# A change to a kernel

A Trainium2 kernel in Tile. Each change is traced through the code before it is run; then its result is given, and at the end why.

## The inputs

From the reference program:

~~~python
D_MODEL = 1024
BATCH = 1
SEQ = 512
DEPTH = 2
GRID_W = 64
CTX_LEN = 256
N_BRANCH = 4
BRANCH_W = 512
Q_BLOCK = 128
ROPE_THETA = 10000.0
NEG_INF = -1e30
LN_EPS = 1e-5
RMS_EPS = 1e-6
MLA_HEADS = 8
MLA_Q_RANK = 256
MLA_KV_RANK = 128
MLA_NOPE = 64
MLA_ROPE = 32
MLA_V = 64
MLA_SCALE = (MLA_NOPE + MLA_ROPE) ** -0.5
RWKV_HEADS = 8
RWKV_HEAD = 64
RWKV_W = RWKV_HEADS * RWKV_HEAD
RWKV_W_LORA = 64
RWKV_A_LORA = 64
RWKV_G_LORA = 128
RWKV_GN_EPS = 64e-5
GQA_HEADS = 8
GQA_KV_HEADS = 2
GQA_HEAD = 64
GQA_SCALE = GQA_HEAD ** -0.5
WIN_HEADS = 8
WIN_KV_HEADS = 2
WIN_HEAD = 64
WINDOW = 128
WIN_SCALE = WIN_HEAD ** -0.5
PEER_HEADS = 8
PEER_N_KEYS = 128
PEER_EXPERTS = PEER_N_KEYS * PEER_N_KEYS
PEER_TOPK = 16
PEER_DQ = 128
PEER_BLOCK = 128
DEEPNORM_ALPHA = (2 * DEPTH) ** 0.25
DEEPNORM_BETA = (8 * DEPTH) ** -0.25
MLA_IN = MLA_Q_RANK + MLA_KV_RANK + MLA_ROPE
RWKV_IN = 3 * RWKV_W + 2 * RWKV_W_LORA + 2 * RWKV_A_LORA + RWKV_G_LORA
GATE_IN = N_BRANCH * D_MODEL
~~~

The reference program's inputs, by name, type and shape:

~~~text
x: float32 [1, 512, 1024]
c: float32 [1, 1024]
ctx: float32 [1, 256, 1024]
c_ctx: float32 [1024]
ada_w: float32 [2, 1024, 6144]
ada_b: float32 [2, 6144]
w_in: float32 [2, 1024, 7968]
mla_q_norm: float32 [2, 256]
mla_kv_norm: float32 [2, 128]
mla_w_uq: float32 [2, 256, 768]
mla_w_ukv: float32 [2, 128, 1024]
rwkv_mu: float32 [2, 2, 1920]
rwkv_w0: float32 [2, 2, 512]
rwkv_w2: float32 [2, 2, 64, 512]
rwkv_a0: float32 [2, 2, 512]
rwkv_a2: float32 [2, 2, 64, 512]
rwkv_g2: float32 [2, 128, 512]
rwkv_k_k: float32 [2, 512]
rwkv_k_a: float32 [2, 512]
rwkv_r_k: float32 [2, 8, 64]
rwkv_ln_g: float32 [2, 512]
rwkv_ln_b: float32 [2, 512]
gqa_q_norm: float32 [2, 64]
gqa_k_norm: float32 [2, 64]
win_sink: float32 [2, 8]
w_branch: float32 [2, 4, 512, 1024]
w_out: float32 [2, 1024, 1024]
ln1_g: float32 [2, 1024]
ln1_b: float32 [2, 1024]
peer_wq: float32 [2, 1024, 1024]
peer_keys: float32 [2, 8, 2, 128, 64]
peer_u: float32 [2, 16384, 1024]
peer_v: float32 [2, 16384, 1024]
ln2_g: float32 [2, 1024]
ln2_b: float32 [2, 1024]
~~~

## The kernel

This version passes the check below. Parts that the changes do not touch are left out, as marked.

~~~python
import math
from contextlib import ExitStack
import concourse.bass as bass
import concourse.tile as tile
from concourse import mybir
from concourse._compat import with_exitstack
F32 = mybir.dt.float32
F32R = mybir.dt.float32r
BF = mybir.dt.bfloat16
U32 = mybir.dt.uint32
AF = mybir.ActivationFunctionType
OP = mybir.AluOpType
AX = mybir.AxisListType
PSUM = bass.MemoryType.PSUM
DRAM = bass.MemoryType.DRAM
P = 128
D = 1024
DC = 8
TL = 512
TC = 256
T = TL + TC
# ... lines 22 to 32 left out
NE = 128
GT = 32
GATHER = (1, 1)
LAG = 24
# ... lines 37 to 41 left out
C_ID, C_ONE, C_IND, C_GMF, C_GMB, C_WMP, C_WMN, C_IOTA, C_SMF = [i * 128 for i in range(9)]
# ... lines 43 to 52 left out
def tile_backbone(ctx: ExitStack, tc: tile.TileContext, I, out, taps=None, upto=99):
    nc = tc.nc
    sy, ac, ve, gp, pe = nc.sync, nc.scalar, nc.vector, nc.gpsimd, nc.tensor
    cnt = [0]
    def nm(s):
        cnt[0] += 1
        return f"{s}_{cnt[0]}"
# ... lines 60 to 64 left out
        if taps is not None and name in taps:
# ... lines 66 to 83 left out
    iota = cst[:, C_IOTA:C_IOTA + P]
# ... lines 85 to 115 left out
    gdr = dram.tile([24, P, NE, GT], F32, name="gdr")
    ascr = dram.tile([NE, P, T], F32, name="ascr")
# ... lines 118 to 124 left out
    def split(pool, src, shape, tag, bufs=None, heng=None, leng=None):
        kw = {} if bufs is None else {"bufs": bufs}
        H = pool.tile(shape, F32R, name=nm(tag + "H"), tag=tag + "H", **kw)
        L = pool.tile(shape, F32R, name=nm(tag + "L"), tag=tag + "L", **kw)
        splitH(heng or ac, H, src)
        (leng or ve).tensor_tensor(L, src, H.bitcast(F32), op=OP.subtract)
        return H, L
    def mm_acc(outs, lhs, rhs, nk):
        for k in range(nk):
            lH, lL = lhs(k)
            rH, rL = rhs(k)
            for a, (lw, rw) in enumerate(((lH, rH), (lH, rL), (lL, rH))):
                for o, lo, hi in outs:
                    pe.matmul(o, lw, rw[:, lo:hi], start=(k == 0 and a == 0), stop=(k == nk - 1 and a == 2))
    def c3(x):
        return x.rearrange("p (c t) -> p c t", t=CH)
    def tr(o, i, n=P):
        pe.transpose(o, i, ident[:n, :n])
    wp = ctx.enter_context(tp(name="wp", bufs=2))
    def view(t, shape):
        if len(shape) == 2:
            return t[:, :shape[1]]
        return t[:, :shape[1] * shape[2]].rearrange("p (a b) -> p a b", b=shape[2])
    def wraw(src, shape, ring=None, bufs=None):
        raw = view((ring or wp).tile([P, 1024], F32, name=nm("wr"), tag="wr", bufs=bufs), shape)
# ... lines 150 to 152 left out
    def wtile(src, shape, pool=None, ring=None):
        pool = pool or wp
        raw = wraw(src, shape, ring)
        H = view(pool.tile([P, 1024], F32R, name=nm("wH"), tag="wH"), shape)
        L = view(pool.tile([P, 1024], F32R, name=nm("wL"), tag="wL"), shape)
        with tc.high_priority():
            ac.copy(H, raw)
            lsplit[0] = ve.tensor_tensor(L, raw, H.bitcast(F32), op=OP.subtract)
        return H, L
    lsplit = [None]
    sc32 = cons.tile([P, DC, 32], F32, name="sc32")
    ve.memset(sc32, 0.0)
    def ada_round(l, r, ps, sb, ring=None):
# ... lines 166 to 176 left out
        pt = ps.tile([P, 512], F32, name="pl")
# ... lines 178 to 191 left out
        ps = es.enter_context(tp(name="adaps", bufs=2, space=PSUM))
# ... lines 193 to 200 left out
        sl, sc = ExitStack(), ExitStack()
        pl = sl.enter_context(tp(name=f"xlat{l}", bufs=1, side="right"))
        pc = sc.enter_context(tp(name=f"xctx{l}", bufs=1, side="right"))
        return sl, sc, [[p.tile([P, DC, n], F32R, name=nm("X")) for _ in range(2)] for p, n in ((pl, TL), (pc, TC))]
    xlat, xctx, X = xtiles(0)
    for l in range(DEPTH):
        last = l == DEPTH - 1
        TN = TL if last else T
        NB = TN // P
        src_x = I["xc"] if l == 0 else xscr
        (XLH, XLL), (XCH, XCL) = X
        with xlat:
            T3B = 12
            with xctx, ExitStack() as e1:
# ... lines 215 to 244 left out
                with ExitStack() as er:
# ... lines 246 to 259 left out
                    def feature(f, m):
                        W = wload(I["w_rwkv"][l, f], [P, DC, P])
                        pw = psw.tile([P, 1024], F32, name="pw")
# ... lines 263 to 277 left out
                        pw = psw.tile([P, 1024], F32, name="pw")
# ... lines 279 to 353 left out
                        pb = psw.tile([P, 1024], F32, name="pw")
# ... lines 355 to 360 left out
                        pv = psw.tile([P, 1024], F32, name="pw")
# ... lines 362 to 373 left out
                    for hp in range(4):
# ... lines 375 to 384 left out
                        late = [lambda v=v, hp=hp: values(hp, v), prepare(hp, r, k, v, kk, rt)]
# ... lines 386 to 424 left out
                def rope(dst, x, b, nh, hd):
# ... lines 426 to 432 left out
                    t4 = t2.rearrange("p h (i two) -> p h i two", two=2)
# ... lines 434 to 437 left out
                def latent(nat):
                    st = s1.tile([P, 6, 2], F32, name="mst")
# ... lines 440 to 464 left out
                def heads(br, nat):
                    ac.dma_start(vscr[br], nat[:, :, 640:768])
                    if br == 0:
                        st = s1.tile([P, 6, 10], F32, name="gst")
# ... lines 469 to 487 left out
                        pw = psw.tile([P, 1024], F32, name="pw")
# ... lines 489 to 497 left out
                def gate_chunk(f, lat, cx, pp, dst):
                    W = wload(I["w_gate"][l, f], [P, DC, P])
                    pw = pp.tile([P, 1024], F32, name="pw")
# ... lines 501 to 529 left out
            with ExitStack() as e2:
                rw = e2.enter_context(tp(name=f"rw{l}", bufs=1))
                psw = e2.enter_context(tp(name=f"s2w{l}", bufs=2, space=PSUM))
                psg = e2.enter_context(tp(name=f"s2g{l}", bufs=1, space=PSUM))
# ... lines 534 to 538 left out
                NDb = rw.tile([P, 32, 32], F32, name="ND")
# ... lines 540 to 548 left out
                class Halves:
# ... lines 550 to 555 left out
                    def load(self, rows, src, first):
                        t = self.t[(0 if first else 1) ^ self.d][rows]
                        if self.d:
                            sy.dma_start(t, src(6, 12) if first else src(0, 6))
                        elif first:
                            sy.dma_start(t[:, 0:4], src(8, 12))
                            sy.dma_start(t[:, 4:6], src(0, 2))
                        else:
                            sy.dma_start(t, src(2, 8))
# ... lines 565 to 576 left out
                def rwkv_pair(hp, loaded):
                    AR, BK, UV = loaded
                    PCs = [pcs[:, hp, d, :] for d in range(2)]
                    X = rw.tile([P, 32, 32], F32, name=nm("X"), tag="X", bufs=1)
# ... lines 581 to 583 left out
                    for d in range(2):
                        for q in (range(3), (2, 1, 0))[d]:
                            pg = psw.tile([P, 1024], F32, name="pw")
# ... lines 587 to 599 left out
                    W = rw.tile([P, 32, 32], F32, name=nm("W"), tag="W", bufs=1)
# ... lines 601 to 636 left out
                    pz = psw.tile([P, 1024], F32, name="pw")
# ... lines 638 to 646 left out
                    po = psw.tile([P, 1024], F32, name="pw")
# ... lines 648 to 659 left out
                    for s in range(NCH):
# ... lines 661 to 663 left out
                        pt = psg.tile([P, 512], F32, name="pg")
# ... lines 665 to 671 left out
                            p0s = psw.tile([P, 2, 512], F32, name="pw", tag="pw")
# ... lines 673 to 678 left out
                        pu = psc.tile([P, 512], F32, name="pc")
# ... lines 680 to 704 left out
                            py = psw.tile([P, 2, 512], F32, name="pw", tag="pw")
# ... lines 706 to 727 left out
                    nb = NB
# ... lines 729 to 742 left out
                    pt = psw.tile([P, 1024], F32, name="pw")
# ... lines 744 to 750 left out
                    pg2 = psw.tile([P, 1024], F32, name="pw")
# ... lines 752 to 756 left out
                def gate_lat(f):
                    H, L = wtile(I["w_gate"][l, f], [P, DC, P])
# ... lines 759 to 781 left out
        LH = [(0, TN // 2), (TN // 2, TN)]
        def dh(n):
            return [(0, 256), (256, n)] if n > 512 else [(0, n)]
        def mean_mm(pm, z, c, lo, hi):
            pe.matmul(pm[:, :hi - lo], ones, z[:, c, lo:hi], start=(c == 0), stop=(c == DC - 1))
        def fold(pool, go, bo, m, kshift, kscale):
            G2 = pool.tile([P, DC, 2], F32, name=nm("G2"), tag="G2")
            B2 = pool.tile([P, DC, 2], F32, name=nm("B2"), tag="B2")
            sc = m[:, kscale * 8:kscale * 8 + 8, :]
# ... lines 791 to 794 left out
        def layer_norm(pool, psv, pm, z, lo, hi, go, bo, dst, GB=None, dests=None, nat=None):
            n = hi - lo
            nb = n // P
# ... lines 798 to 808 left out
            st = pool.tile([P, 8], F32, name=nm("lnst"), tag="lnst", bufs=2)[:, :2 * nb]
# ... lines 810 to 816 left out
            for c in range(DC):
                zc = z[:, c, lo:hi]
                ve.tensor_tensor(zc, zc, pr[:, :n], op=OP.mult)
                if GB is not None:
                    h = lt("hx")
                    for a, b, s in segs(lo, hi):
                        H, L = dests(c, a, b, s)
# ... lines 824 to 828 left out
                    if nat is not None:
                        for b0, t in nat:
                            if lo <= b0 < hi:
                                pt = psv.tile([P, 512], F32, name="pv")
# ... lines 833 to 836 left out
        def gather(rows, tab, ix):
            gp.indirect_dma_start(out=rows, out_offset=None, in_=tab,
                                  in_offset=bass.IndirectOffsetOnAxis(ap=ix, axis=0))
        NY = GATHER[l]
        ND = NB - NY
        TD = ND * P
        NG = TD // GT
        with ExitStack() as ep:
            bigp = ep.enter_context(tp(name=f"big{l}", bufs=1))
            gat = ep.enter_context(tp(name=f"gat{l}", bufs=1))
            def big():
                return bigp.tile([P, DC * TN], F32, name=nm("big"), tag="big")
            gix = [gat.tile([P, P], U32, name=f"gix{y}") for y in range(NY)]
            gcw = [gat.tile([P, P], F32, name=f"gcw{y}") for y in range(NY)]
            hn = [gat.tile([P, D], F32, name=f"hn{y}") for y in range(NY)]
            acc = big().rearrange("p (c t) -> p c t", c=DC)
            with ExitStack() as e3:
# ... lines 854 to 860 left out
                def merge(i, first, Y, ps=None):
                    YH, YL = Y
                    for dp in range(DC // 2):
                        H, L = wtile(I["w_branch"][l, i, dp], [P, 8, P])
# ... lines 865 to 881 left out
                def attend(pool, q, kx, vx, scale, h, o, o0, ranges, masks, sink):
# ... lines 883 to 885 left out
                    S = psw.tile([P, 1024], F32, name="pw")
# ... lines 887 to 904 left out
                    pt = pool.tile([P, T], F32, name=nm("pt"), tag="pt", bufs=3)
# ... lines 906 to 920 left out
                def branch(bi, pool, qget, kget, vget, scale, window, sinks):
                    YH, YL = ytiles()
                    for hp in range(4):
                        for lo, hi, s in streams_l:
                            o = pso.tile([P, 512], F32, name="po")
                            for b in range(lo // P, hi // P):
                                for h in (2 * hp, 2 * hp + 1):
# ... lines 928 to 930 left out
                                    elif window:
# ... lines 932 to 934 left out
                                        if b > 0:
                                            masks.append((512 - nl, wmp))
                                        if b < 3:
                                            masks.append((512 - P, wmn))
                                    else:
                                        rg = [(0, 0, TL), (512, TL, TC)]
                                    attend(pool, qget(h, b), kget(h), vget(h), scale, h, o, b * P - lo, rg, masks,
                                           None if sinks is None else sinks[:, h:h + 1])
                            ac.copy(YH[:, hp, lo:hi], o[:, :hi - lo])
                            ve.tensor_tensor(YL[:, hp, lo:hi], o[:, :hi - lo], YH[:, hp, lo:hi].bitcast(F32),
                                             op=OP.subtract)
                    if taps is not None and f"y{bi}{l}" in taps:
                        tap(f"y{bi}{l}", YH.bitcast(F32))
                    return YH, YL
                yraw = yp.tile([P, 4, TN], F32, name=nm("yraw"), tag="YH")
                YB = ytiles()
                for hp in range(4):
                    ac.dma_start(yraw[:, hp, :], ybscr[:, hp, :TN])
                    ac.copy(YB[0][:, hp, :], yraw[:, hp, :])
                    ve.tensor_tensor(YB[1][:, hp, :], yraw[:, hp, :], YB[0][:, hp, :].bitcast(F32), op=OP.subtract)
                with ExitStack() as em:
                    ml = em.enter_context(tp(name=f"ml{l}", bufs=1))
                    qT = ml.tile([P, 8, TN], F32, name="qT")
                    kT = ml.tile([P, 8, T], F32, name="kT")
                    vm = ml.tile([P, 6, 512], F32, name="vm")
                    with ExitStack() as em2:
# ... lines 961 to 965 left out
                        sy.dma_start(dT, mlascr)
                        sy.dma_start(uq, I["w_uq"][l].rearrange("(c p) n -> p c n", p=P))
                        sy.dma_start(ukv, I["w_ukv"][l])
                        sy.dma_start(kr, krscr)
                        for b in range(6):
                            ts = slice(b * P, (b + 1) * P)
                            for nme in ("q", "k") if b < NB else ("k",):
                                pw = psw.tile([P, 1024], F32, name="pw")
                                x = m2.tile([P, 8, 96], F32, name=nm("xqk"), tag="xqk", bufs=2)
                                if nme == "q":
# ... lines 976 to 980 left out
                                    if b < 4:
                                        ac.copy(x[:, :, :64], p3[:, :, :64])
# ... lines 983 to 987 left out
                                        ve.tensor_tensor(t1, p3[:, :, 64:], cos.unsqueeze(1).to_broadcast([P, 8, 32]),
                                                         op=OP.mult)
                                        x4 = p3[:, :, 64:].rearrange("p h (i two) -> p h i two", two=2)
                                        t4 = t2.rearrange("p h (i two) -> p h i two", two=2)
                                        for j in range(2):
                                            ve.tensor_tensor(t4[:, :, :, j], x4[:, :, :, 1 - j],
                                                             sin[:, :, j].unsqueeze(1).to_broadcast([P, 8, 16]),
                                                             op=OP.mult)
                                        ve.tensor_tensor(x[:, :, 64:], t1, t2, op=OP.add)
                                    else:
                                        ac.copy(x, p3)
                                else:
# ... lines 1000 to 1002 left out
                                    ac.copy(x[:, :, :64], p3[:, :, :64])
                                    gp.tensor_copy(x[:, :, 64:], kr[:, b:b + 1, :].to_broadcast([P, 8, 32]))
                                    ve.tensor_copy(vm[:, b, :].rearrange("p (h d) -> p h d", d=64), p3[:, :, 64:])
                                dst = qT if nme == "q" else kT
                                for h0 in (0, 4):
                                    pt = pst.tile([P, 512], F32, name="ptp")
                                    for j in range(4):
                                        tr(pt[:96, j * P:(j + 1) * P], x[:, h0 + j, :])
                                    ac.copy(dst[:96, h0:h0 + 4, ts], pt[:96].rearrange("p (j t) -> p j t", t=P))
# ... lines 1012 to 1015 left out
                with ExitStack() as em:
                    at = em.enter_context(tp(name=f"at2{l}", bufs=1))
                    prev, pi = YA, 0
                    for br in range(2):
                        gq = em.enter_context(tp(name=f"gq{br}{l}", bufs=1))
                        qg = gq.tile([P, 4, TN], F32, name="qg")
                        kg = gq.tile([P, 2, T], F32, name="kg")
                        vg = gq.tile([P, 6, P], F32, name="vg")
                        sy.dma_start(qg, qscr[br][:, :, :TN])
                        sy.dma_start(kg, kscr[br])
                        sy.dma_start(vg, vscr[br])
# ... lines 1027 to 1038 left out
            ring = ep.enter_context(tp(name=f"ring{l}", bufs=4))
            with ExitStack() as eh:
                hp_ = eh.enter_context(tp(name=f"hp{l}", bufs=1, side="right"))
                HH = hp_.tile([P, DC, TN], F32R, name="HH")
                HL = hp_.tile([P, DC, TN], F32R, name="HL")
                with ExitStack() as e4:
# ... lines 1045 to 1049 left out
                    AH = o4.tile([P, DC, TN], F32R, name="AH")
                    AL = o4.tile([P, DC, TN], F32R, name="AL")
                    z = acc
                    for dc in range(DC):
                        ac.copy(AH[:, dc, :], acc[:, dc, :])
                        ve.tensor_tensor(AL[:, dc, :], acc[:, dc, :], AH[:, dc, :].bitcast(F32), op=OP.subtract)
                    gth = o4.tile([P, DC, 2], F32, name="gth")
                    ve.tensor_scalar(gth, mods[l][:, 16:24, :], 0.5 / ALPHA, None, op0=OP.mult)
                    GB = fold(o4, V_LN1G, V_LN1B, mods[l], 3, 4)
                    for lo, hi in LH:
                        pm = psm.tile([P, 512], F32, name="pm")
                        for dc in range(DC):
                            H, L = wtile(I["w_out"][l, dc], [P, DC, P])
                            xr = o4.tile([P, TN // 2], F32, name=nm("xr"), tag="xr", bufs=3)
                            ac.dma_start(xr, src_x[:, dc, lo:hi])
                            pw = psw.tile([P, 512], F32, name="pw")
                            mm_acc([(pw[:, :hi - lo], lo, hi)],
                                   lambda k: (H[:, k, :], L[:, k, :]), lambda k: (AH[:, k, :], AL[:, k, :]), DC)
                            for a, b, s in segs(lo, hi):
                                ve.scalar_tensor_tensor(z[:, dc, a:b], pw[:, a - lo:b - lo], gth[:, dc, s:s + 1],
                                                        xr[:, a - lo:b - lo], op0=OP.mult, op1=OP.add)
                            mean_mm(pm, z, dc, lo, hi)
                        layer_norm(o4, psv, pm, z, lo, hi, V_LN1G, V_LN1B, xmscr, GB,
                                   lambda c, a, b, s: (HH[:, c, a:b], HL[:, c, a:b]),
                                   [((ND + y) * P, hn[y]) for y in range(NY)])
                tap(f"xm{l}", xmscr[:, :, :TN])
                if upto < 6:
                    return
                with ExitStack() as e5:
                    t5 = e5.enter_context(tp(name=f"t5{l}", bufs=1))
                    u5 = e5.enter_context(tp(name=f"u5{l}", bufs=1))
                    x5 = e5.enter_context(tp(name=f"x5{l}", bufs=1))
                    psu = e5.enter_context(tp(name=f"t5u{l}", bufs=4, space=PSUM))
                    pss = e5.enter_context(tp(name=f"t5s{l}", bufs=2, space=PSUM))
                    psg = e5.enter_context(tp(name=f"t5g{l}", bufs=2, space=PSUM))
                    V16 = t5.tile([P, NB, 8, 2, 16], F32, name="V16")
# ... lines 1086 to 1119 stand in the diff
                        ve.tensor_tensor(cand[:, :, 16:72].rearrange("p h (a b) -> p h a b", b=8),
                                         v1[:, :, 1:8].unsqueeze(3).to_broadcast([P, 8, 7, 8]),
# ... lines 1122 to 1127 stand in the diff
                            x, v, ix = cand[:, h, :], best[:, h, :], pos[:, h, :]
                            x2 = t5.tile([P, P], F32, name=nm("sc2"), tag="sc2", bufs=3)
                            ve.max(v[:, 0:8], x)
                            ve.match_replace(x2[:, :80], v[:, 0:8], x, -3.0e38)
# ... lines 1132 to 1139 stand in the diff
                        ve.tensor_scalar(cu, pos, 7, None, op0=OP.bitwise_and)
                        rf, cf, t9, af, bf = st("rf"), st("cf"), st("t9"), st("af"), st("bf")
                        ve.tensor_copy(rf, ru)
# ... lines 1143 to 1231 stand in the diff
            if upto < 7:
                return
            acc = big().rearrange("p (c t) -> p c t", c=DC)
            stay = TD <= 384
            GV = 4
            an = ep.enter_context(tp(name=f"an{l}", bufs=1))
            gth = an.tile([P, DC, 2], F32, name="gth2")
            ve.tensor_scalar(gth, mods[l][:, 40:48, :], 1.0 / ALPHA, None, op0=OP.mult)
            def residual(c, lo, hi, src, pool, bufs=None):
                xr = pool.tile([P, 512], F32, name=nm("xr"), tag="xr", bufs=bufs)[:, :hi - lo]
                sy.dma_start(xr, xmscr[:, c, lo:hi])
                for a, b, s in segs(lo, hi):
                    ve.scalar_tensor_tensor(acc[:, c, a:b], src[:, a - lo:b - lo], gth[:, c, s:s + 1],
                                            xr[:, a - lo:b - lo], op0=OP.mult, op1=OP.add)
            accn = [an.tile([P, D], F32, name=f"accn{y}") for y in range(NY)]
            def norm_psum():
                return (ep.enter_context(tp(name=f"n7m{l}", bufs=2, space=PSUM)),
                        ep.enter_context(tp(name=f"n7v{l}", bufs=2, space=PSUM)))
            if not stay:
                psm, psn = norm_psum()
            with ExitStack() as e6:
                x6 = e6.enter_context(tp(name=f"x6{l}", bufs=1))
                x6v = e6.enter_context(tp(name=f"x6s{l}", bufs=2 if stay else 6))
                psv = e6.enter_context(tp(name=f"x6v{l}", bufs=1 if stay else 4, space=PSUM))
                vtab = I["peer_v"].rearrange("l i j d -> (l i j) d")
                feed = [(j, y) for j in range(NE) for y in range(-1, NY)]
                ready = []
                def fetch():
                    if not feed:
                        return
                    j, y = feed.pop(0)
                    raw = ring.tile([P, D], F32, name=nm("vr"), tag="wr")
                    if y < 0:
                        sy.dma_start(raw, I["peer_v"][l][:, j, :])
                    else:
                        gather(raw, vtab, gix[y][:, j:j + 1])
                    ready.append(raw)
                def vload(j):
                    pool = wp if j % (2 if stay else 4) == 0 else x6v
                    raw = ready.pop(0)
                    H = pool.tile([P, D], F32R, name=nm("wH"), tag="wH")
                    L = pool.tile([P, D], F32R, name=nm("wL"), tag="wL")
                    ac.copy(H, raw)
                    return raw, H, L
                def vrest(raw, H, L):
                    ve.tensor_tensor(L, raw, H.bitcast(F32), op=OP.subtract)
                    fetch()
                    return H, L
                def chosen(j):
                    for y in range(NY):
                        rows = ready.pop(0)
                        if j == 0:
                            ve.tensor_scalar(accn[y], rows, gcw[y][:, 0:1], None, op0=OP.mult)
                        else:
                            ve.scalar_tensor_tensor(accn[y], rows, gcw[y][:, j:j + 1], accn[y],
                                                    op0=OP.mult, op1=OP.add)
                        fetch()
                NGR = NE // GV
                GA, AT = {}, {}
                def loadg(g):
                    if g < NGR:
                        GA[g] = x6.tile([P, NG, GV, GT], F32, name=nm("Gt"), tag="Gt", bufs=2)
                        sy.dma_start(GA[g], gdr[0:NG, :, GV * g:GV * g + GV, :].rearrange("b p j t -> p b j t"))
                def loada(h):
                    if h < NE // 2:
                        AT[h] = x6.tile([P, 2, TD], F32, name=nm("at"), tag="at", bufs=3)
                        sy.dma_start(AT[h], ascr[2 * h:2 * h + 2, :, :TD].rearrange("j p t -> p j t"))
                CC, VV = {}, {}
                def aux(j):
                    g, jj = j // GV, j % GV
                    def a0():
                        if jj == 0:
                            CC[g] = [x6.tile([P, GV, TD], F32R, name=nm(n), tag=n, bufs=2) for n in ("CH", "CL")]
                        VV[j] = vload(j)
                        at = AT[j // 2][:, j % 2]
                        ve.tensor_tensor(at.rearrange("p (b t) -> p b t", t=GT),
                                         at.rearrange("p (b t) -> p b t", t=GT), GA[g][:, :, jj, :], op=OP.mult)
                        if jj == GV - 1:
                            loadg(g + 2)
                    def a1():
                        ac.copy(CC[g][0][:, jj], AT[j // 2][:, j % 2])
                        VV[j] = vrest(*VV[j])
                    def a2():
                        ve.tensor_tensor(CC[g][1][:, jj], AT[j // 2][:, j % 2], CC[g][0][:, jj].bitcast(F32), op=OP.subtract)
# ... lines 1316 to 1318 left out
                for _ in range(4):
# ... lines 1320 to 1326 left out
                with tc.manual_schedule(engines={mybir.EngineType.PE, mybir.EngineType.DVE,
                                                 mybir.EngineType.Activation}):
# ... lines 1329 to 1331 left out
                    if stay:
                        for j in range(NE):
                            nxt = aux(j + 1) if j < NE - 1 else []
                            H, L = VV.pop(j)
                            CH_, CL_ = CC[j // GV]
                            for dc in range(DC):
                                ds = slice(dc * P, (dc + 1) * P)
                                for i, (w, x) in enumerate(((H, CH_), (H, CL_), (L, CH_))):
                                    pe.matmul(pacc[dc][:, :TD], w[:, ds], x[:, j % GV, :], start=(j == 0 and i == 0),
                                              stop=(j == NE - 1 and i == 2))
                                if dc % 2 and nxt:
                                    nxt.pop(0)()
                    else:
                        for g in range(NGR):
                            nxt = [f for j in range(GV * (g + 1), min(NE, GV * (g + 2))) for f in aux(j)]
                            Vs = [VV.pop(GV * g + k) for k in range(GV)]
                            CH_, CL_ = CC[g]
                            for lo, hi in dh(TD):
                                for dc in range(DC):
                                    pv = psv.tile([P, 512], F32, name="pv")
                                    mm_acc([(pv[:, :hi - lo], lo, hi)],
                                           lambda k: (Vs[k][0][:, dc * P:(dc + 1) * P], Vs[k][1][:, dc * P:(dc + 1) * P]),
                                           lambda k: (CH_[:, k, :], CL_[:, k, :]), GV)
                                    if nxt:
                                        nxt.pop(0)()
# ... lines 1357 to 1361 left out
                if stay:
                    n7 = e6.enter_context(tp(name=f"xr{l}", bufs=4))
                    for c in range(DC):
                        residual(c, 0, TD, pacc[c], n7)
# ... lines 1366 to 1372 left out
            if not last:
                xlat, xctx, X = xtiles(l + 1)
                GB = fold(n7, V_LN2G, V_LN2B, mods[l + 1], 0, 1)
                def dests(c, a, b, s):
                    o = TL * s
                    return X[s][0][:, c, a - o:b - o], X[s][1][:, c, a - o:b - o]
            for lo, hi in ((0, TD), (TD, TN)) if stay else ((0, 256), (256, TN)):
                if hi == TN:
                    for y in range(NY):
                        b0 = (ND + y) * P
                        for c0 in (0, 4):
                            pt = psn.tile([P, 512], F32, name="pv")
                            for c in range(4):
                                tr(pt[:, c * P:(c + 1) * P], accn[y][:, (c0 + c) * P:(c0 + c + 1) * P])
# ... lines 1387 to 1394 left out
def host_layout(inputs):
    import numpy as np
    A = {k: np.asarray(v) for k, v in inputs.items()}
# ... lines 1398 to 1400 left out
    def lhs(w):
        L, K, M = w.shape
# ... lines 1403 to 1493 left out
~~~

## The check

Each version is built for the chip and then run in the instruction-level simulator with its race detector on. The run must end, and the outputs must be finite and agree with the reference within bounds. A version can fail by a data race, a semaphore race, a deadlock, NaN or inf, wrong values, a read of memory that it has not written, or a refusal by the build. The simulator fills memory that was never written with NaN and refuses most reads of bytes that still belong to an earlier tile. Tile gives a tile its slot at its first write; tiles of one tag take their slots in the order in which the code first writes them, while other ready work may be reordered; a deadlock over slots is found when the kernel is built. The race detector takes semaphore waits and drains, with what follows from them, as order. Queue order serves between TensorE's matmuls and transposes, except in the row-tile case below; on another engine it does not order a compute instruction's write after an earlier compute instruction's read, whatever the distance. It also counts as data races, when nothing orders them, two engines on one PSUM bank and 32-partition quadrant, reads included; two matmuls from different row tiles of one tiling mode into one bank and quadrant; and two Pool instructions in which different Q7 cores both read or both write the same 16 partitions, the cores being counted from each operand's start partition. A wait on an engine's compute instruction covers its earlier compute instructions. Most reads of SBUF or PSUM bytes last written under another tensor's name are refused, padding included.

## Change 1, to the kernel above

~~~diff
--- before.py
+++ after.py
@@ -1086,34 +1086,21 @@
                     I16 = t5.tile([P, NB, 8, 2, 16], U32, name="I16")
                     keys = t5.tile([P, 8, P], F32, name="keys")
                     sy.dma_start(keys, I["keysT"][l])
-                    for lo, hi in LH:
-                        nb = (hi - lo) // P
-                        for h in range(8):
-                            H, L = wtile(I["peer_wq"][l, h], [P, DC, P])
-                            q = t5.tile([P, TN // 2], F32, name=nm("pq"), tag="pq", bufs=2)
-                            pw = psu.tile([P, 512], F32, name="pu")
-                            mm_acc([(pw[:, :hi - lo], lo, hi)],
-                                   lambda k: (H[:, k, :], L[:, k, :]), lambda k: (HH[:, k, :], HL[:, k, :]), DC)
-                            ac.copy(q, pw[:, :hi - lo])
-                            sc = t5.tile([P, 2, TN // 2], F32, name=nm("sc"), tag="sc", bufs=2)
+                    clock = {"pe": 0.0, "ve": 0.0}
+                    work = []
+                    def topk(lo, h, sc):
+                        for j in range((LH[0][1]) // P):
                             for s in range(2):
-                                pz = pss.tile([P, 512], F32, name="ps")
-                                for j in range(nb):
-                                    pe.matmul(pz[:, j * P:(j + 1) * P],
-                                              q[s * 64:s * 64 + 64, j * P:(j + 1) * P],
-                                              keys[s * 64:s * 64 + 64, h, :], start=True, stop=True)
-                                ac.copy(sc[:, s, :], pz[:, :nb * P])
-                            for j in range(nb):
-                                for s in range(2):
-                                    x = sc[:, s, j * P:(j + 1) * P]
-                                    v, ix = V16[:, lo // P + j, h, s, :], I16[:, lo // P + j, h, s, :]
-                                    x2 = t5.tile([P, P], F32, name=nm("sc2"), tag="sc2", bufs=3)
-                                    ve.max(v[:, 0:8], x)
-                                    ve.match_replace(x2, v[:, 0:8], x, -3.0e38)
-                                    ve.max(v[:, 8:16], x2)
-                                    ve.max_index(ix[:, 0:8], v[:, 0:8], x)
-                                    ve.max_index(ix[:, 8:16], v[:, 8:16], x2)
-                    def select(b):
+                                x = sc[:, s, j * P:(j + 1) * P]
+                                v, ix = V16[:, lo // P + j, h, s, :], I16[:, lo // P + j, h, s, :]
+                                x2 = t5.tile([P, P], F32, name=nm("sc2"), tag="sc2", bufs=3)
+                                ve.max(v[:, 0:8], x)
+                                ve.match_replace(x2, v[:, 0:8], x, -3.0e38)
+                                ve.max(v[:, 8:16], x2)
+                                ve.max_index(ix[:, 0:8], v[:, 0:8], x)
+                                ve.max_index(ix[:, 8:16], v[:, 8:16], x2)
+                                yield 1.05
+                    def select(b, out):
                         v1, v2 = V16[:, b, :, 0, :], V16[:, b, :, 1, :]
                         cand = t5.tile([P, 8, 80], F32, name=nm("cand"), tag="cand", bufs=2)
                         ve.tensor_tensor(cand[:, :, 0:16], v2, v1[:, :, 0:1].to_broadcast([P, 8, 16]), op=OP.add)
@@ -1122,6 +1109,7 @@
                                          v2[:, :, 0:8].unsqueeze(2).to_broadcast([P, 8, 7, 8]), op=OP.add)
                         ve.tensor_tensor(cand[:, :, 72:80], v1[:, :, 8:16], v2[:, :, 0:1].to_broadcast([P, 8, 8]),
                                          op=OP.add)
+                        yield 0.9
                         best = t5.tile([P, 8, 16], F32, name=nm("best"), tag="best", bufs=2)
                         pos = t5.tile([P, 8, 16], U32, name=nm("pos"), tag="pos", bufs=2)
                         for h in range(8):
@@ -1132,8 +1120,12 @@
                             ve.max(v[:, 8:16], x2[:, :80])
                             ve.max_index(ix[:, 0:8], v[:, 0:8], x)
                             ve.max_index(ix[:, 8:16], v[:, 8:16], x2[:, :80])
+                            yield 0.8
                         def st(name):
                             return t5.tile([P, 8, 16], F32, name=nm(name), tag="st", bufs=8)
+                        w = st("w")
+                        ve.tensor_tensor(w, best, best[:, :, 0:1].to_broadcast([P, 8, 16]), op=OP.subtract)
+                        ac.activation(w, w, AF.Exp)
                         ru = t5.tile([P, 8, 16], U32, name=nm("ru"), tag="ru", bufs=2)
                         cu = t5.tile([P, 8, 16], U32, name=nm("cu"), tag="cu", bufs=2)
                         ve.tensor_scalar(ru, pos, 3, None, op0=OP.logical_shift_right)
@@ -1143,89 +1135,189 @@
                         ve.tensor_copy(cf, cu)
                         ve.scalar_tensor_tensor(t9, rf, 9.0, cf, op0=OP.is_equal, op1=OP.mult)
                         ve.tensor_scalar(af, rf, -1.0, 0.0, op0=OP.add, op1=OP.max)
+                        yield 1.6
                         ve.tensor_tensor(af, af, t9, op=OP.add)
                         ve.tensor_tensor(bf, cf, t9, op=OP.subtract)
                         ve.tensor_scalar(rf, rf, 1.0, 8.0, op0=OP.is_equal, op1=OP.mult)
                         ve.tensor_tensor(bf, bf, rf, op=OP.add)
                         i16 = t5.tile([P, 8, 2, 16], F32, name=nm("i16"), tag="i16", bufs=2)
                         ve.tensor_copy(i16, I16[:, b])
+                        zs = t5.tile([P, 8], F32, name=nm("zs"), tag="zs", bufs=2)
+                        ve.tensor_reduce(zs, w, axis=AX.X, op=OP.add)
+                        ve.reciprocal(zs, zs)
+                        ve.tensor_tensor(w, w, zs.unsqueeze(2).to_broadcast([P, 8, 16]), op=OP.mult)
+                        yield 1.6
                         sel = []
                         for s, pf in ((0, af), (1, bf)):
                             oh = t5.tile([P, 8, 16, 16], F32, name=nm("oh"), tag="oh", bufs=1)
                             ve.tensor_tensor(oh, pf.unsqueeze(3).to_broadcast([P, 8, 16, 16]),
                                              iota[:, :16].unsqueeze(1).unsqueeze(1).to_broadcast([P, 8, 16, 16]),
                                              op=OP.is_equal)
+                            yield 2.2
                             ve.tensor_tensor(oh, oh, i16[:, :, s, :].unsqueeze(2).to_broadcast([P, 8, 16, 16]),
                                              op=OP.mult)
+                            yield 2.2
                             o_ = st("sel")
                             ve.tensor_reduce(o_, oh, axis=AX.X, op=OP.add)
                             sel.append(o_)
-                        w = st("w")
-                        ve.tensor_tensor(w, best, best[:, :, 0:1].to_broadcast([P, 8, 16]), op=OP.subtract)
-                        ac.activation(w, w, AF.Exp)
-                        zs = t5.tile([P, 8], F32, name=nm("zs"), tag="zs", bufs=2)
-                        ve.tensor_reduce(zs, w, axis=AX.X, op=OP.add)
-                        ve.reciprocal(zs, zs)
-                        ve.tensor_tensor(w, w, zs.unsqueeze(2).to_broadcast([P, 8, 16]), op=OP.mult)
-                        return [x.rearrange("p h k -> p (h k)") for x in (sel[0], sel[1], w)]
-                    for y in range(NY):
-                        si, sj, w = select(ND + y)
-                        ve.scalar_tensor_tensor(si, si, 128.0, sj, op0=OP.mult, op1=OP.add)
-                        if l:
-                            ve.tensor_scalar(si, si, float(l * NE * NE), None, op0=OP.add)
-                        ve.tensor_copy(gix[y], si)
-                        ve.tensor_copy(gcw[y], w)
-                    for b in range(ND):
-                        sel = select(b)
-                        pt = pss.tile([P, 512], F32, name="ps")
-                        for j, x in enumerate(sel):
-                            tr(pt[:, j * P:(j + 1) * P], x)
-                        T3 = t5.tile([P, 3, P], F32, name=nm("T3"), tag="T3", bufs=2)
-                        ac.copy(T3, pt[:, :384].rearrange("p (j t) -> p j t", t=P))
-                        for hb in range(P // GT):
-                            Gs = big()[:, :NE * GT].rearrange("p (n t) -> p n t", t=GT)
-                            for t4 in range(0, GT, 4):
-                                t_ = hb * GT + t4
-                                pg = psg.tile([P, 4, P], F32, name="pg")
-                                A = t5.tile([P, 4, P], F32, name=nm("A"), tag="A", bufs=2)
-                                ve.tensor_tensor(A, iota.unsqueeze(1).to_broadcast([P, 4, P]),
-                                                 T3[:, 0, t_:t_ + 4].unsqueeze(2).to_broadcast([P, 4, P]),
-                                                 op=OP.is_equal)
-                                for j in range(4):
-                                    B = t5.tile([P, P], F32, name=nm("B"), tag="B", bufs=6)
-                                    ve.tensor_scalar(B, iota, T3[:, 1, t_ + j:t_ + j + 1], T3[:, 2, t_ + j:t_ + j + 1],
-                                                     op0=OP.is_equal, op1=OP.mult)
-                                    pe.matmul(pg[:, j, :], A[:, j, :], B, start=True, stop=True)
-                                ac.copy(Gs[:, :, t4:t4 + 4], pg.rearrange("p t j -> p j t"))
-                            ac.dma_start(gdr[b * (P // GT) + hb], Gs)
+                            yield 2.2
+                        out.extend(x.rearrange("p h k -> p (h k)") for x in (sel[0], sel[1], w))
+                    def route():
+                        for y in range(NY):
+                            o = []
+                            yield from select(ND + y, o)
+                            si, sj, w = o
+                            ve.scalar_tensor_tensor(si, si, 128.0, sj, op0=OP.mult, op1=OP.add)
+                            if l:
+                                ve.tensor_scalar(si, si, float(l * NE * NE), None, op0=OP.add)
+                            ve.tensor_copy(gix[y], si)
+                            ve.tensor_copy(gcw[y], w)
+                            todo.extend((k, y) for k in range(P))
+                            yield 0.8
+                        last_ = None
+                        for b in range(ND):
+                            o = []
+                            yield from select(b, o)
+                            pt = pss.tile([P, 512], F32, name="ps")
+                            for j, x in enumerate(o):
+                                tr(pt[:, j * P:(j + 1) * P], x)
+                            T3 = t5.tile([P, 3, P], F32, name=nm("T3"), tag="T3", bufs=2)
+                            ac.copy(T3, pt[:, :384].rearrange("p (j t) -> p j t", t=P))
+                            N0 = t5.tile([P, P], F32, name=nm("N0"), tag="N0", bufs=2)
+                            ac.mul(N0, T3[:, 0, :], -1.0)
+                            yield 0.0
+                            for hb in range(P // GT):
+                                for t4 in range(0, GT, 4):
+                                    t_ = hb * GT + t4
+                                    A = t5.tile([P, 4, P], F32, name=nm("A"), tag="A", bufs=2)
+                                    for j in range(4):
+                                        ac.activation(A[:, j, :], iota, AF.Square, bias=N0[:, t_ + j:t_ + j + 1])
+                                    ac.activation(A, A, AF.Relu, bias=1.0, scale=-1.0)
+                                    Bs = [t5.tile([P, P], F32, name=nm("B"), tag="B", bufs=8) for _ in range(4)]
+                                    for j in range(4):
+                                        ve.tensor_scalar(Bs[j], iota, T3[:, 1, t_ + j:t_ + j + 1],
+                                                         T3[:, 2, t_ + j:t_ + j + 1], op0=OP.is_equal, op1=OP.mult)
+                                    if last_ is not None:
+                                        place(*last_)
+                                    last_ = (b * (P // GT) + hb, t4, A, Bs)
+                                    yield 1.05
+                        place(*last_)
+                    Gs_ = [None]
+                    def place(i, t4, A, Bs):
+                        if t4 == 0:
+                            Gs_[0] = big()[:, :NE * GT].rearrange("p (n t) -> p n t", t=GT)
+                        Gs = Gs_[0]
+                        pg = psg.tile([P, 4, P], F32, name="pg")
+                        for j in range(4):
+                            pe.matmul(pg[:, j, :], A[:, j, :], Bs[j], start=True, stop=True)
+                        clock["pe"] += 0.46
+                        ac.copy(Gs[:, :, t4:t4 + 4], pg.rearrange("p t j -> p j t"))
+                        if t4 == GT - 4:
+                            ac.dma_start(gdr[i], Gs)
+                    def background():
+                        while work and clock["ve"] <= clock["pe"]:
+                            c = next(work[0], None)
+                            if c is None:
+                                work.pop(0)
+                            else:
+                                clock["ve"] += c
                     acts = [u5.tile([P, P], F32, name=f"acts{y}") for y in range(NY)]
                     utab = I["peer_u"].rearrange("l e d -> (l e) d")
-                    todo = [(k, y) for k in range(P) for y in range(NY)]
+                    todo = []
                     held = []
-                    def dots(n):
-                        for rows, k, y in held[:n]:
-                            with tc.high_priority(), tc.issue_after(lsplit[0].ins):
-                                ve.scalar_tensor_tensor(rows, rows, 1.0, hn[y], op0=OP.mult, op1=OP.mult,
-                                                        accum_out=acts[y][:, k:k + 1])
-                        del held[:n]
-                    for j in range(NE):
-                        H, L = wtile(I["uT"][l, j], [P, DC, P], x5 if j % 3 == 2 else wp, ring=ring)
-                        a = u5.tile([P, TD], F32, name=nm("ga"), tag="ga", bufs=3)
-                        for lo, hi in dh(TD):
-                            pu = psu.tile([P, 512], F32, name="pu")
-                            mm_acc([(pu[:, :hi - lo], lo, hi)],
-                                   lambda k: (H[:, k, :], L[:, k, :]), lambda k: (HH[:, k, :], HL[:, k, :]), DC)
-                            ac.activation(a[:, lo:hi], pu[:, :hi - lo], AF.Gelu)
-                        ac.dma_start(ascr[j][:, :TD], a)
-                        dots(len(held))
-                        n = len(todo) * 1.0 / max(1, NE - 1 - j)
-                        while j >= LAG and todo and len(held) < n:
+                    order = []
+                    nu = 0
+                    for i in range(16):
+                        if i >= 6:
+                            order.append(("u", nu))
+                            nu += 1
+                        order.append(("q", i))
+                    order += [("u", j) for j in range(nu, NE)]
+                    raws, HLs, span = {}, {}, [0]
+                    def load(n):
+                        if n < len(order):
+                            kind, i = order[n]
+                            raws[n] = view(ring.tile([P, 1024], F32, name=nm("wr"), tag="wr"), [P, DC, P])
+                            sy.dma_start(raws[n], I["peer_wq"][l, i % 8] if kind == "q" else I["uT"][l, i])
+                    def cut(n):
+                        if n < len(order):
+                            raw = raws.pop(n)
+                            pool = x5 if n % 3 == 2 else wp
+                            HLs[n] = [view(pool.tile([P, 1024], F32R, name=nm(t), tag=t), [P, DC, P]) for t in ("wH", "wL")]
+                            ac.copy(HLs[n][0], raw)
+                            ve.tensor_tensor(HLs[n][1], raw, HLs[n][0].bitcast(F32), op=OP.subtract)
+                            clock["ve"] += 1.15
+                    def rows_in(n):
+                        span[0] = span[0] or len(todo) and (len(order) - 2 - n) / len(todo)
+                        if todo and n >= len(order) - 2 - len(todo) * span[0]:
                             k, y = todo.pop(0)
                             rows = ring.tile([P, D], F32, name=nm("rows"), tag="wr")
-                            with tc.high_priority():
-                                gather(rows, utab, gix[y][:, k:k + 1])
+                            gather(rows, utab, gix[y][:, k:k + 1])
                             held.append((rows, k, y))
-                    dots(len(held))
+                    def dot():
+                        rows, k, y = held.pop(0)
+                        ve.scalar_tensor_tensor(rows, rows, 1.0, hn[y], op0=OP.mult, op1=OP.mult,
+                                                accum_out=acts[y][:, k:k + 1])
+                        clock["ve"] += 1.2
+                    def product(n, pw, lo, hi):
+                        H, L = HLs[n]
+                        for k in range(DC):
+                            for i, (w, x) in enumerate(((H, HH), (H, HL), (L, HH))):
+                                pe.matmul(pw[:, :hi - lo], w[:, k, :], x[:, k, lo:hi], start=(k == 0 and i == 0),
+                                          stop=(k == DC - 1 and i == 2))
+                            clock["pe"] += 3 * (hi - lo) / 2400.0
+                            if k % 2:
+                                background()
+                    def scores(i, q):
+                        lo, hi = LH[i // 8]
+                        nb = (hi - lo) // P
+                        sc = t5.tile([P, 2, TN // 2], F32, name=nm("sc"), tag="sc", bufs=2)
+                        for s in range(2):
+                            pz = pss.tile([P, 512], F32, name="ps")
+                            for j in range(nb):
+                                pe.matmul(pz[:, j * P:(j + 1) * P], q[s * 64:s * 64 + 64, j * P:(j + 1) * P],
+                                          keys[s * 64:s * 64 + 64, i % 8, :], start=True, stop=True)
+                            ac.copy(sc[:, s, :], pz[:, :nb * P])
+                        clock["pe"] += 0.23 * nb
+                        work.append(topk(lo, i % 8, sc))
+                        if i == 15:
+                            work.append(route())
+                    with tc.manual_schedule(engines={mybir.EngineType.PE, mybir.EngineType.DVE,
+                                                     mybir.EngineType.Activation}):
+                        for n in range(3):
+                            load(n)
+                        for n in range(2):
+                            cut(n)
+                        late = None
+                        for n, (kind, i) in enumerate(order):
+                            load(n + 3)
+                            cut(n + 2)
+                            rows_in(n)
+                            if kind == "q":
+                                lo, hi = LH[i // 8]
+                                pw = psu.tile([P, 512], F32, name="pu")
+                                product(n, pw, lo, hi)
+                                q = t5.tile([P, TN // 2], F32, name=nm("pq"), tag="pq", bufs=2)
+                                ac.copy(q, pw[:, :hi - lo])
+                                if late:
+                                    scores(*late)
+                                late = (i, q)
+                            else:
+                                a = u5.tile([P, TD], F32, name=nm("ga"), tag="ga", bufs=3)
+                                for lo, hi in dh(TD):
+                                    pu = psu.tile([P, 512], F32, name="pu")
+                                    product(n, pu, lo, hi)
+                                    if late:
+                                        scores(*late)
+                                        late = None
+                                    ac.activation(a[:, lo:hi], pu[:, :hi - lo], AF.Gelu)
+                                ac.dma_start(ascr[i][:, :TD], a)
+                            del HLs[n]
+                            while len(held) > 1 or held and n == len(order) - 1:
+                                dot()
+                        for x in work:
+                            for _ in x:
+                                pass
                     for y in range(NY):
                         ac.activation(acts[y], acts[y], AF.Gelu)
                         ve.tensor_tensor(gcw[y], gcw[y], acts[y], op=OP.mult)
~~~

### Trace

1. Inventory, in the diff's order.
 - The plain q loop becomes the generator `topk(lo, h, sc)`, which reads `sc` (tag "sc", bufs 2) and writes V16 and I16.
 - `select` becomes a generator. `w` (tag "st", bufs 8) and `zs` move earlier, with yields between parts.
 - `route()` builds gix and gcw, fills `todo`, and makes T3, the new N0, A (now on ScalarE) and B (bufs 8).
 - `place` writes pg (PSUM) and Gs, and sends a DMA to gdr.
 - `background`, `clock` and `work` decide how much DVE work is emitted.
 - `order` mixes 16 "q" items with 128 "u" items.
 - `load`, `cut`, `rows_in`, `dot`, `product` and `scores` use ring "wr" (4), wH/wL, psu, pss, "pq" (2) and "sc" (2).
 - `manual_schedule` covers PE, DVE and Activation. A final loop drains `work`.

2. Ring "wr", 4 slots. At trip n, `load(n + 3)` takes a slot while raw n+2 and at most one held row are live, which makes 3. `cut(n + 2)` reads raw n+2. `rows_in` may then take one more slot. `while len(held) > 1` leaves one row. No trip needs a fifth slot before an earlier one has been read in code order, so the ring holds.

3. wH/wL. `n % 3 == 2` uses x5 (bufs=1), otherwise wp (bufs=2). At trip n, `cut(n + 2)` writes the slot last used by item n-1, whose product is already emitted. Items 0 and 1 sit in wp, 2 in x5, 3 reuses item 0's slot at trip 1, and 5 reuses item 2's at trip 3. All readers come earlier in code order. This closes.

4. "pq", bufs 2. At a q trip the new q is written before `scores(*late)` reads the previous one, so two are live. The one before that has been read by its own `scores`. This is sufficient.

5. "sc", bufs 2. `scores` writes a new sc with `ac.copy(sc[:, s, :], ...)`, but the reads are inside `topk`, emitted only when `while work and clock["ve"] <= clock["pe"]` allows. Can a third sc be written before the oldest has had all its reads emitted? Numbers for layer 0: TN = 768, LH[0] = (0, 384), `topk` has 3*2 = 6 chunks of 1.05. A q product adds 0.48 per k, and `background` is called every 0.96. `scores` adds 0.69 and `cut` adds 1.15 to ve.
 - Before trip 0: ve 2.30. Trip 0: ve 3.45, pe 3.84.
 - Trip 1: ve 4.60, pe 7.68; scores(0) gives pe 8.37.
 - Trip 2: ve 5.75. Calls at pe 9.33, 10.29, 11.25 and 12.21 emit 4, 1, 1 chunks and then the pop; ve 12.05. scores(1): pe 12.90.
 - Trip 3: ve 13.20. Calls at 13.86, 14.82, 15.78 and 16.74 emit one chunk each; topk 1 has 4 of 6, ve 17.40. scores(2) reuses sc0's slot, fully read. pe 17.43.
 - Trip 4: ve 18.55. Call 18.39 emits none. 19.35 and 20.31 finish topk 1. 21.27 pops it and emits chunk 1 of topk 2; ve 21.70. scores(3) reuses sc1's slot, fully read. pe 21.96.
 - Trip 5: ve 22.85. Call 22.92 emits chunk 2 (23.90), 23.88 emits none, 24.84 emits chunk 3 (24.95), 25.80 emits chunk 4 (26.00). Then scores(4) runs.
 At scores(4) both slots are held: sc3 is unread and sc2 still has chunks 5 and 6 unemitted.

6. Does that only delay, or does it close a cycle? After scores(4), pe is 26.49. Trip 6 (u0) begins with `cut(8)`: `ac.copy(HLs[n][0], raw)` follows the sc4 copy on Activation, and `ve.tensor_tensor(HLs[n][1], raw, HLs[n][0]...)` needs that copy. ve becomes 27.15. The first `background` call of this trip comes at pe 27.13 and emits nothing. The next, at 27.77, emits topk 2's chunk 5. So in written order:
 - Activation: sc4 copy, then the H8 copy. The sc4 copy needs sc2's slot.
 - DVE: the L8 subtraction, then topk 2 chunks 5 and 6, the last readers of sc2. The subtraction needs H8.
 The sc4 copy waits for chunks 5 and 6, those stand behind L8, L8 waits for H8, and H8 stands behind the sc4 copy. Both engines are in `manual_schedule(engines=...)`, whose purpose is to keep written order. Its body is not printed. Under that order the cycle is closed. The near tie of 23.90 against 23.88 does not rescue it, as one more chunk leaves chunk 6 outstanding.

7. Gather count. `order` has 16 + 128 = 144 items. q0..q5 stand at 0..5, u0 at 6, q6 at 7, and q15 at 25. `scores(15)` runs as `late` at trip 26, and only there is `route()` appended. `todo` receives 128 pairs (NY = 1), at the earliest during trip 26, after that trip's `rows_in`. `rows_in` pops one per call under an `if`, and trips 27..143 give at most 117. Are the other rows dotted elsewhere? The closing `while` empties `held` only, and `for x in work` gathers nothing. So at least 11 columns of `acts[0]` are never written, while `ac.activation(acts[y], acts[y], AF.Gelu)` reads all 128. That is a second fault, reached only when the simulator runs.

8. A on ScalarE. Square of (iota - index) is 0 at the match and at least 1 elsewhere for whole numbers, and Relu(1 - x) gives exact one-hot values. N0 is a [P,1] SBUF bias, written by `ac.mul` before use. The operands are legal.

9. "B", bufs 8. Four belong to the pending `last_` and four are new, so `place` reads the old four before the next four are written. A has bufs 2 with the same one-step delay. Both suffice. In `place`, big() is first written by the Gs copy at t4 == 0, after the previous block's DMA has been written down.

10. "st", bufs 8: w, rf, cf, t9, af, bf and two `sel` tiles make 8, all within one `select`. The next select's first `st` comes after the last reader of these eight, in `tr` or the gcw copy, is emitted. This closes.

11. Weighing. Step 5 is arithmetic fixed while the code is traced, in layer 0, and step 6 makes it a slot cycle across Activation and DVE that is found when the kernel is built. The unwritten columns of step 7 are equally certain but would be met only in simulation. The forecast is a deadlock over the "sc" slots, with the unwritten read of `acts` as second choice should the ordered block be looser than its name.

Verdict before the run: it deadlocks (chance of passing: 3 in 100).

### Result

The version deadlocked.

~~~text
DeadlockException: Deadlock detected!
Tile wr_4389_38689 (needed by I-38690, InstDMACopy from kernel.py::151) is waiting for a slot of tag 'wr' of pool 'wp' (bufs=2); all of that tag's slots are held by wr_4376_38553, wr_4381_38620.
Tile sc_1914_15908 (needed by I-15913, InstTensorCopy from kernel.py::1280) is waiting for a slot of tag 'sc' of pool 't50' (bufs=2); all of that tag's slots are held by sc_1898_15784, sc_1906_15846.
Tile wr_1944_16184 (needed by I-16185, InstDMACopy from kernel.py::1241) is waiting for a slot of tag 'wr' of pool 'ring0' (bufs=4); all of that tag's slots are held by wr_1907_15857, wr_1915_15919, wr_1927_16032, wr_1933_16077.
Tile ps_15964 (needed by I-15965, InstMatmult from kernel.py::1278) is waiting for a slot of tag 'ps' (without tag= or offset=, a tile's tag is its name) of pool 't5s0' (bufs=2); all of that tag's slots are held by ps_15909, ps_15914.
If the tiles on a line above must be live at the same time, raise bufs= for their tag or give some of them another tag.
  line 1581, in kernel: with _tile.TileContext(nc) as tc:
~~~

## Trying a fix

Steps 5 and 6 found it: `sc_1914_15908` is the tile of `scores(4)`, its copy is I-15913, and `sc_1898_15784` and `sc_1906_15846` are sc2 and sc3. The `wr` and `ps` lines queue behind that copy. Step 7's missing gathers, a separate fault, are mended too.

~~~diff
--- before.py
+++ after.py
@@ -1250,5 +1250,5 @@
                     def rows_in(n):
                         span[0] = span[0] or len(todo) and (len(order) - 2 - n) / len(todo)
-                        if todo and n >= len(order) - 2 - len(todo) * span[0]:
+                        while todo and n >= len(order) - 2 - len(todo) * span[0]:
                             k, y = todo.pop(0)
                             rows = ring.tile([P, D], F32, name=nm("rows"), tag="wr")
@@ -1272,4 +1272,7 @@
                         lo, hi = LH[i // 8]
                         nb = (hi - lo) // P
+                        while len(work) > 1:
+                            for c in work.pop(0):
+                                clock["ve"] += c
                         sc = t5.tile([P, 2, TN // 2], F32, name=nm("sc"), tag="sc", bufs=2)
                         for s in range(2):
~~~

At most one unfinished `topk` now remains when `scores` takes an sc tile, so the older slot's readers precede the copy in written order. The `while` empties `todo` by trip 142. While `span` exceeds 0.5 it takes at most two rows a trip; with one held row and raw n+3 these fill exactly four ring slots. The risks are that full ring and faults in the new ScalarE path that the deadlock hid. Chance of passing: 77 in 100.

The patched version passed the check.

The run confirms that the patched version builds and passes; it was not run on a chip. The patch cures the slot cycle at its source. It gives up the clock pacing for whatever remains of an older `topk` when `scores` needs a tile. Both hunks ran together, so neither is proven alone, and the count of four ring slots was not measured separately. No other printed tag needs the same mend.

## Why change 1 failed

Tile's slots, together with the order that the manual block keeps, decide it: a new tile needs a slot whose earlier readers do not have to wait, directly or through another engine, for work that stands behind its first write. Before the change, all readers of `sc` were written in the same head iteration, outside any manual block. The second fault has its own rule: every column of `acts` must be written before the Gelu reads it, or the simulator meets unwritten memory.

On a chip. The build stops while the instructions are being ordered, so no program exists and nothing reaches a chip.

The trace in hindsight. Steps 5 and 6 decided it, and their clocks agree when recounted: 26.00 against 25.80 at `scores(4)`, then 27.15 against 27.13. Step 6 leaned on the unprinted body of `manual_schedule`; the result supports its reading. Step 7's count holds by the code: q15 stands at 25, and trips 27 to 143 allow 117 gathers for 128 pairs. The failing version stopped in the build, before that read, so no run showed it; the patched version replaces the `if` by a `while`. The result does not test steps 8 to 10 separately.

To carry over. When a tile's readers move into a generator paced by estimated clocks inside a manually ordered block, step the clocks by hand and check whether every reader of the oldest slot is emitted before the next tile of that tag is first written. A reader emitted later closes a cycle only if it, or work kept ahead of it on its engine, waits for that write or for work kept behind it, as L8 waits for H8 here; otherwise it only delays the write. Also count the trips left to a one-per-trip queue against its entries.
